# A change to a kernel

A Trainium2 kernel in raw Bass. Each change is traced through the code before it is run; then its result is given, and at the end why.

## The inputs

From the reference program:

~~~python
D_MODEL = 1024
BATCH = 1
SEQ = 512
DEPTH = 1
MIX_WIDTH = D_MODEL
GLA_HEADS = 4
GLA_DV = MIX_WIDTH // 2 // GLA_HEADS
GLA_DK = GLA_DV // 2
GLA_GATE_RANK = 16
GLA_GATE_NORM = 16.0
GLA_CHUNK = 64
SWA_HEAD_DIM = 64
SWA_Q_HEADS = MIX_WIDTH // 2 // SWA_HEAD_DIM
SWA_KV_HEADS = 2
SWA_BLOCK = 128
SWA_WINDOW = 128
REL_BUCKETS = 32
REL_MAX_DIST = 128
D_FF = 4 * D_MODEL
NORM_EPS = 1e-6
COL_SIZES = (
    GLA_HEADS * GLA_DK,
    GLA_HEADS * GLA_DK,
    GLA_HEADS * GLA_DV,
    GLA_HEADS * GLA_DV,
    2 * GLA_GATE_RANK,
    SWA_Q_HEADS * SWA_HEAD_DIM,
    SWA_KV_HEADS * SWA_HEAD_DIM,
    SWA_KV_HEADS * SWA_HEAD_DIM,
)
IN_COLS = int(sum(COL_SIZES))
SPLITS = [int(s) for s in np.cumsum(COL_SIZES)[:-1]]
DEPTH_2 = 2
HEAD_DIM = 64
Q_HEADS = 8
KV_HEADS = 2
GROUP = Q_HEADS // KV_HEADS
ATTN_WIDTH = Q_HEADS * HEAD_DIM
KV_WIDTH = KV_HEADS * HEAD_DIM
WINDOW = 128
BLOCK = 128
POOL_WIDTH = D_MODEL - ATTN_WIDTH
POOL_WINDOWS = (2, 4, 8, 16)
CONV_K = 31
def setup_inputs(seed=0):
    out = dict(first_inputs(seed))
    for name, value in second_inputs(seed + 1).items():
        if name != "x":
            out[name + "_2"] = value
    return out
def setup_inputs(seed=0):
    import zlib
    import numpy as np
    out = dict(_drawn_inputs(seed))
    spreads = {}
    factors = {'gla_norm': 2.888,
     'swa_sink': 64.0,
     'norm_mix_post': 2.937,
     'norm_mlp_pre': 10.244,
     'norm_mlp_post': 13.203,
     'a_sinks_2': 24.874,
     'c_dw_b_2': 15.511,
     'c_ln_b_2': 48.02,
     'pre_norm_2': 2.671,
     'post_norm_2': 11.351,
     'b_pool_scale_2': 3.141,
     'c_ln_g_2': 18.327}
    for name, (base, spread) in spreads.items():
        noise = np.random.default_rng([zlib.crc32(name.encode()), seed]).standard_normal(out[name].shape)
        drawn = base * np.exp(spread * noise) if base else spread * noise
        out[name] = __import__('jax').numpy.asarray(drawn.astype(out[name].dtype))
    for name, factor in factors.items():
        out[name] = (out[name] * factor).astype(out[name].dtype)
    return out
~~~

## The kernel

This version passes the check below. Parts that the changes do not touch are left out, as marked.

~~~python
import numpy as np
import concourse.bass as bass
from concourse import mybir
from contextlib import ExitStack
F32 = mybir.dt.float32
F32R = mybir.dt.float32r
I32 = mybir.dt.int32
ALU = mybir.AluOpType
ACT = mybir.ActivationFunctionType
AX = mybir.AxisListType
P = 128
TOK = 512
NBLK = TOK // P
D = 1024
KT = D // P
CW = 256
# ... lines 17 to 19 left out
QA, KA, VA, GA, ZA, QS, KS, WIN_COLS = 0, 256, 512, 1024, 1536, 1568, 2080, 2336
AQ, AKV, AGA, AU, AGB, AIN_COLS = 0, 512, 768, 1280, 1792, 2304
GLA_C = 64
# ... lines 23 to 26 left out
BAND1 = 3 * P
REPEAT = 16
BAND2 = 2 * P
# ... lines 30 to 36 stand in the diff
PE_TAPS = 16
PASSES = PE_TAPS // 4
Y_TAPS = 8
X_TAPS = TAPS - PE_TAPS - Y_TAPS
LAG = 2
SHIFTED = 4 * (PASSES - 1) + TOK
GLUW = CPAD + TOK
V_PRE1, V_POST1, V_PREM, V_POSTM, V_PRE2A, V_POST2A, V_PRE2B, V_POST2B = [8 * i for i in range(8)]
# ... lines 45 to 51 stand in the diff
def up_chunk(q, j):
    return N_UP + 4 * q + j
# ... lines 54 to 58 left out
        tiles += [(n, b, b, "D") for b in range(NBLK)]
    for q in range(4):
        for j in range(2):
            tiles += [(up_chunk(q, j), m, m, "D") for m in range(4)]
# ... lines 63 to 65 left out
    tiles += [(N_KV, m, m, "D") for m in range(2)]
    tiles += [(N_Q, m, (2, 3, 0, 1)[m], "D") for m in range(4)]
    for n in (N_U, N_GB):
        tiles += [(n, m, m % 2, "D") for m in range(4)]
    for n in (N_AO0, N_AO1):
        tiles += [(n, b, b, "D") for b in range(NBLK)]
# ... lines 72 to 77 left out
TILES = all_tiles()
TILE_AT = {(n, m): e for e, (n, m, _, _) in enumerate(TILES)}
# ... lines 80 to 88 left out
    return CW if n in (N_KV, N_GX, N_GY) else 2 * CW
# ... lines 90 to 103 left out
    hot = np.zeros((33, 512), np.float32)
    seen = n <= 128
    hot[bucket[seen], np.arange(511)[seen]] = 1.0
# ... lines 107 to 113 left out
    restart = np.broadcast_to((np.arange(TOK) % GLA_C != 0), (P, TOK))
# ... lines 115 to 121 left out
    bias = -slopes[None, :, None] * dist[:, None, :]
# ... lines 123 to 132 left out
        self.eng, self.sem, self.n, self.reg, self.per = eng, sem, 0, None, 0
    def link(self, ins):
        self.n += 1
        ins.then_inc(self.sem, 1)
        self.eng.wait_ge(self.sem, self.n if self.reg is None else self.reg * self.per + self.n)
# ... lines 138 to 142 left out
def block_kernel(nc, a, out):
    ctx = ExitStack()
    with ctx:
        top = [(nc.sbuf_base + 31) // 32 * 32]
        def at(name, shape, offset, dt=F32):
            return nc.alloc_sbuf_tensor_at(name, shape, dt, offset=offset)
        def sb(name, shape, dt=F32):
            size = 4 * int(np.prod(shape[1:]))
            t = at(name, shape, top[0], dt)
            top[0] += (size + 31) // 32 * 32
            return t
        def sem(name):
            return ctx.enter_context(nc.semaphore(name))
        bases = [top[0] + n * 4 * 2 * KT * CW for n in range(4)]
# ... lines 157 to 167 stand in the diff
        ident_ones = sb("ident_ones", [P, 2 * P])
        ident, ones = ident_ones[:, 0:P], ident_ones[:, P:2 * P]
        vec = sb("vec", [P, V_N])
        eps = sb("eps", [P, 1])
        arena = top[0]
# ... lines 173 to 184 left out
        va_tok = m1("va_tok", [P, NBLK, 512])
        ga = m1("ga", [P, 4, TOK])
        masks = m1("masks", [P, 2, P])
        restart = m1("restart", [P, TOK])
        zz = m1("zz", [32, TOK])
        gate_w = m1("gate_w", [32, 2, 256])
        decay = m1("decay", [P, 2, 2, NCH])
        late = m1.pos[0]
        sA = arena_alloc(late)
        bias1 = sA("bias1", [P, 8, BAND1])
# ... lines 195 to 197 left out
        v1 = sA("v1", [P, TOK])
        v1_tok = sA("v1_tok", [P, NBLK, P])
        lg1 = sA("lg1", [P, 2, 2, LGW])
        pT1 = sA("pT1", [P, 3 * 2 * P])
# ... lines 202 to 208 stand in the diff
        gx, gl, bb = sq[:, 0, :], sq[:, 1, :], sq_sum
        gA = arena_alloc(late)
        S = gA("S", [P, 2, 2, NCH, P])
        Am = gA("Am", [P, 6, TOK])
        x_tok = at("x_tok", [P, NBLK, D], arena)
        relw = at("relw", [33, 8], arena + 4 * NBLK * D)
# ... lines 215 to 220 stand in the diff
        zr = at("zr", [P, 2, TOK], arena + 92 * KB)
        zq = at("zq", [P, 2, TOK], arena + 96 * KB)
        eA = arena_alloc(arena + 4 * KT * TOK)
# ... lines 224 to 274 left out
        acc = ctx.enter_context(nc.psum_tensor("acc", [P, 4, 512], F32))
        psT = ctx.enter_context(nc.psum_tensor("psT", [P, 2, 512], F32))
        ps6 = ctx.enter_context(nc.psum_tensor("ps6", [P, 512], F32))
        ps7 = ctx.enter_context(nc.psum_tensor("ps7", [P, 512], F32))
# ... lines 279 to 282 left out
        relF_dram = nc.dram_tensor("relF_dram", [8, REPEAT, 512], F32, kind="Internal").ap()
        raw_ready = [sem("raw_ready0"), sem("raw_ready1")]
        hi_done = sem("hi_done")
        lo_done = sem("lo_done")
        tile_done = [sem("tile_done0"), sem("tile_done1")]
        evac_done = sem("evac_done")
        x_in = [sem(f"x_in{b}") for b in range(NBLK)]
        vec_in = sem("vec_in")
        vec_ps = sem("vec_ps")
        vec_done = sem("vec_done")
# ... lines 293 to 296 left out
        gatew_set = sem("gatew_set")
        relf_ps = sem("relf_ps")
        relf_sb = sem("relf_sb")
# ... lines 300 to 313 stand in the diff
        pool_step = sem("pool_step")
        kx_done = sem("kx_done")
# ... lines 316 to 324 left out
        pv_done = sem("pv_done")
# ... lines 326 to 333 stand in the diff
        bb_done = sem("bb_done")
# ... lines 335 to 416 left out
        def attention_unit(k, work):
            steps = [("qk", k)] if k < STEPS else []
            steps += [("transpose", k - 1)] if 1 <= k <= STEPS else []
            steps += [("softmax", k)] if k < STEPS else []
# ... lines 421 to 426 stand in the diff
                    ("evacuate", c + 1, 0), ("evacuate", c + 1, 1), ("split", c + 3),
                    ("tile", c + 2, 0), ("tile", c + 2, 1)]
        def mixer1_steps():
# ... lines 430 to 432 left out
            for c in (4, 5, 6, 7, 8):
                for m, half in enumerate(half_tiles(c)[:2 if c == 8 else 4]):
                    work = [half]
                    if m == 0 and c < 9:
# ... lines 437 to 444 stand in the diff
                        work.append((("gla_gate", "gla_decay", "gla_scaled")[(k - 4) % 3], (k - 4) // 3))
                    steps += attention_unit(k, work)
# ... lines 447 to 471 left out
        LG, PT, SM, SINK, BIAS = (lg1, lg2), (pT1, pT2), (sm1, sm2), (sink1, sink2), (bias1, bias2)
        OQ = (oq1, oq2)
# ... lines 474 to 479 stand in the diff
            return (4 if layer == 0 else 0) + hp
        STEPS_OF = (mixer1_steps(), mixer2_steps())
# ... lines 482 to 489 stand in the diff
                if isinstance(c, int) and c < 2:
                    return
                sp.wait_ge(lo_done, c - 1)
            def load(slot, w, n0, rows0=0, width=CW):
                rows = w[rows0:rows0 + D, :].rearrange("(k p) n -> p k n", p=P)
                for kk in (slice(0, KT // 2), slice(KT // 2, KT)):
# ... lines 496 to 514 stand in the diff
                for piece in ((1, 0) if n == N_O0 else (0, 1)):
                    kk = slice(4 * piece, 4 * piece + 4)
                    for at_, n0, width in parts:
                        sp.dma_start(wl[slot][:, kk, at_:at_ + width], rows[:, kk, n0:n0 + width])\
                          .then_inc(wraw[slot][piece], 16)
            def gain(dst, vector, arrived):
                sp.dma_start(dst, bass.AP(vector.tensor, vector.offset, [[0, P], [1, D]])).then_inc(arrived, 16)
# ... lines 522 to 597 left out
            for b in range(NBLK):
                sp.wait_ge(res_done, 3 * NBLK + b + 1)
                sp.dma_start(out[0, b * P:(b + 1) * P, :], rt[:, b, :]).then_inc(out_done, 16)
            sp.wait_ge(out_done, 16 * NBLK)
        @block.tensor
        def _(pe):
            def mm3(dst, hi, lo, x_hi, x_lo, first, last):
                pe.matmul(dst, hi, x_hi, start=first, stop=False)
                pe.matmul(dst, hi, x_lo, start=False, stop=False)
# ... lines 607 to 658 stand in the diff
                ks = range(KT) if half is None else range(4 * half, 4 * half + 4)
                if half == 1:
                    for k in ks:
                        last = mm3(acc[:, bank, :], *w_tiles(c % 2, k, j), act_hi[:, k, :], act_lo[:, k, :],
                                   False, k == KT - 1)
                    last.then_inc(tile_done[j], 1)
# ... lines 665 to 670 left out
                for k in ks:
                    if c == 3:
                        wh, wl = w_hi[:, 1, k, 0:P], w_lo[:, 1, k, 0:P]
                    else:
                        wh, wl = w_tiles(c % 2, k, j)
                    last = mm3(acc[:, bank, :], wh, wl, act_hi[:, k, :], act_lo[:, k, :], k == 0, k == KT - 1)
                    if c == 3 and k == KT - 2:
# ... lines 678 to 683 stand in the diff
                before_ = bank_before(e)
                if before_ is not None:
                    pe.wait_ge(evA_done if before_[0] == "A" else evD_done, before_[1])
            def token_tile(n, b, half, of=(act_hi, act_lo)):
                e, cols = TILE_AT[n, b], slice(0, chunk_width(n))
# ... lines 689 to 766 left out
            def gla_sum(h):
# ... lines 768 to 771 left out
                pe.matmul(sum_bank(h), ones[:, :], sq[:, h % 2, :], start=True, stop=True).then_inc(ogsum_done, 1)
            def ps6_free(layer, at):
                pvs, keys = 16 * layer + before(layer, at, "pv"), before(layer, at, "gla_keys")
                if pvs:
                    pe.wait_ge(oq_done, pvs)
# ... lines 777 to 806 stand in the diff
                        last = pe.transpose(ps7[:, b * P:(b + 1) * P], VT[layer][:, b * P:(b + 1) * P], ident[:, :])
# ... lines 808 to 851 left out
                elif what == "turn":
# ... lines 853 to 856 left out
                    ps7_free(layer, at)
# ... lines 858 to 869 stand in the diff
                        pe.wait_ge(mix1_in, 16 * MIX1_LOADS)
                        pe.wait_ge(evac_done, 7)
                    ps7_free(layer, at)
                    pe.matmul(ps7[:, :], gate_w[:, d, t * P:(t + 1) * P], zz[:, :], start=True, stop=True)\
                      .then_inc(gate_ps, 1)
                elif what == "gla_keys":
                    pe.wait_ge(ks_done, i + 1)
                    ps6_free(layer, at)
                    for b in range(NBLK):
                        last = pe.transpose(ps6[:, b * P:(b + 1) * P], bb[:, b * P:(b + 1) * P], ident[:, :])
# ... lines 880 to 886 stand in the diff
                        pe.wait_ge(S_done, 14)
                    for d in range(2):
                        dst = acc[:, 2:4, :] if d == 0 else psT
# ... lines 890 to 1067 left out
        def _(pool):
            chain = Chain(pool, pool_step)
            pool.memset(eps[:, :], EPS).then_inc(eps_set, 1)
            pool.wait_ge(eps_set, 1)
# ... lines 1072 to 1093 stand in the diff
                if what == "gla_scaled":
                    d, t = i % 2, i // 2
                    pool.wait_ge(evac_done, 10 + t)
                    pool.wait_ge(eb_done, i + 1)
                    if d == 0:
                        pool.wait_ge(enb_done, i + 1)
                        pool.tensor_tensor(kint(d, t), ka[:, t, :], gx[:, :], ALU.mult).then_inc(kint_done, 1)
# ... lines 1101 to 1109 left out
                elif what == "pool_window":
# ... lines 1111 to 1116 left out
                    src = uu[:, i, :]
                    for m in range(i + 1):
                        sh, lo = 1 << m, (2 << m) - 1
                        dst = wsum[:, m % 2, :]
                        chain.link(pool.tensor_tensor(dst[:, lo:], src[:, lo:], src[:, lo - sh:UPAD + TOK - sh], ALU.add))
# ... lines 1122 to 1129 stand in the diff
            pool.memset(uu[:, :, 0:UPAD], 0.0).then_inc(upad_set, 1)
            for step in STEPS_OF[1]:
                mixer_step_pool(1, step)
            pool.wait_ge(ob_done, 4)
            for slot in range(4):
                pool.memset(glu[:, slot, 0:CPAD], 0.0).then_inc(pad_set, 1)
# ... lines 1136 to 1143 left out
            for piece in range(2):
                kk, slot = slice(4 * piece, 4 * piece + 4), N_CO0 % 2
                pool.wait_ge(whi_done, piece_count(N_CO0, piece))
                pool.wait_ge(wlo_done, piece_count(N_CO0, piece) - 1)
                pool.tensor_tensor(wlr[slot][:, kk, :], wl[slot][:, kk, :], wh[slot][:, kk, :].bitcast(F32),
                                   ALU.subtract).then_inc(wlo_done, 1)
        @block.scalar
        def _(act):
            chain = Chain(act, act_step)
            def exp_ln_tables():
# ... lines 1154 to 1159 stand in the diff
            def split(c):
# ... lines 1161 to 1168 stand in the diff
                if isinstance(c, int) and c == 3:
# ... lines 1170 to 1193 stand in the diff
                    act.activation(act_hi[:, k, :], tensor[:, k, :], ACT.Copy).then_inc(act_hi_done, 1)
            def hi(n, piece):
                slot, kk, cols = n % 2, slice(4 * piece, 4 * piece + 4), slice(0, chunk_width(n))
                act.wait_ge(wraw[slot][piece], 16 * sum(chunk_dmas(q) for q in range(slot, n + 1, 2)))
                act.activation(wh[slot][:, kk, cols], wl[slot][:, kk, cols], ACT.Copy).then_inc(whi_done, 1)
# ... lines 1199 to 1246 left out
            def mixer_step_act(layer, step):
# ... lines 1248 to 1263 left out
                elif what == "softmax":
                    w = len(window(layer, i // 4)[0]) * P + 1
                    act.wait_ge(negmax_done, k + 1)
                    for j in range(2):
                        row = LG[layer][:, i % 2, j, 0:w]
                        act.activation(row, row, ACT.Exp, bias=SM[layer][:, i % 2, j, 1:2],
                                       accum_out=SM[layer][:, i % 2, j, 2:3]).then_inc(exp_done, 1)
                elif what == "transpose":
# ... lines 1272 to 1275 left out
                    act.activation(PT[layer][:, 0:w], psTf[:, 0:w], ACT.Copy).then_inc(pTs_done, 1)
                elif what == "turn":
                    o0 = o_tile(layer, 0)
# ... lines 1279 to 1288 stand in the diff
                    if i >= 1:
                        act.wait_ge(ks_done, i)
                    chain.link(act.activation(gl[:, :], gx[:, :], ACT.Abs))
                    chain.link(act.activation(gl[:, :], gl[:, :], ACT.Exp, scale=-1.0))
                    act.activation(gl[:, :], gl[:, :], ACT.Ln, bias=1.0).then_inc(ln_done, 1)
# ... lines 1294 to 1329 left out
            def head_scale(h):
                rr = (bb, eb)[h % 2]
                act.wait_ge(ogsum_done, h + 1)
                if h >= 2:
# ... lines 1334 to 1362 stand in the diff
            head_scale(3)
# ... lines 1364 to 1506 left out
        def _(dve):
            chain = Chain(dve, dve_step)
            c_par = 0
            def split(c):
                slot = (c if isinstance(c, int) else c_par) % 2
                cols = slice(0, P) if isinstance(c, int) and c == 3 else slice(0, CW)
# ... lines 1513 to 1527 stand in the diff
                    dve.tensor_tensor(act_lo[:, k, :], tensor[:, k, :], act_hi[:, k, :].bitcast(F32), ALU.subtract)\
# ... lines 1529 to 1536 stand in the diff
                    dst = (k1, v1)[j][:, :]
                elif c == 3:
                    dst = zz[:, :]
                elif c < 6:
                    if c == 4 and j == 0:
# ... lines 1542 to 1554 stand in the diff
                dve.tensor_tensor(wlr[slot][:, kk, cols], wl[slot][:, kk, cols], wh[slot][:, kk, cols].bitcast(F32),
                                  ALU.subtract).then_inc(wlo_done, 1)
# ... lines 1557 to 1619 left out
            def mixer_step_dve(layer, step):
# ... lines 1621 to 1626 left out
                elif what == "wtile":
                    if step[3:] != (0,):
                        m = step[2]
                        e = TILE_AT[i, m]
                        dst = {N_Q: q2[:, m, :], N_KV: (k2, v2)[m % 2][:, :], N_U: uu[:, m, UPAD:],
# ... lines 1632 to 1637 stand in the diff
                elif what == "softmax":
                    n, hp = i // 4, i % 4
# ... lines 1640 to 1642 left out
                    if i == 0 and layer == 0:
                        dve.wait_ge(bias1_in, 16 * (P // REPEAT))
# ... lines 1645 to 1709 left out
                elif what == "gla_dS":
# ... lines 1711 to 1713 left out
                    for m in range(NCH - 1):
                        for d in range(2):
# ... lines 1716 to 1720 left out
                            else:
                                dve.wait_ge(S_done, count - 1)
                                ins = dve.scalar_tensor_tensor(out=S[:, i, d, to, :], in0=S[:, i, d, n, :],
# ... lines 1724 to 1754 left out
                elif what == "pool_out":
                    lower_halves(o2, (0, 1, 2, 3), 2, 0)
                    for g in range(4):
                        dve.wait_ge(silu2_done, 1 + g)
                        dve.wait_ge(yb_ps, g + 1)
                        src = (ps6[:, :], ps7[:, :], psT[:, 0, :], psT[:, 1, :])[g]
                        dve.scalar_tensor_tensor(out=o2[:, 4 + g, :], in0=src, scalar=vec[:, V_PSC + g:V_PSC + g + 1],
                                                 in1=gb2[:, g, :], op0=ALU.mult, op1=ALU.mult).then_inc(ob_done, 1)
                        if g >= 1:
                            lower_halves(o2, (3 + g,), 2, 3 + g)
                    lower_halves(o2, (7,), 2, 7)
# ... lines 1766 to 1782 stand in the diff
            gla_normed(2)
# ... lines 1784 to 1865 left out
            def y_tap(t, i):
# ... lines 1867 to 1873 left out
                else:
                    dve.wait_ge(y_step, Y_TAPS * t + i)
                    ins = dve.scalar_tensor_tensor(out=sums, in0=src, scalar=scale, in1=sums, op0=ALU.mult, op1=ALU.add)
# ... lines 1877 to 1968 left out
    given.update(shapes=shape_constants(), onehot=t5_bucket_onehot(), alibi=alibi_band(),
                 vectors=vector_rows(given))
# ... lines 1971 to 1978 left out
~~~

## The check

Each version is built for the chip and then run in the instruction-level simulator with its race detector on. The run must end, and the outputs must be finite and agree with the reference within bounds. A version can fail by a data race, a semaphore race, a deadlock, NaN or inf, wrong values, a read of memory that it has not written, or a refusal by the build. The simulator fills memory that was never written with NaN and refuses most reads of bytes that still belong to an earlier tile. The race detector takes semaphore waits and drains, with what follows from them, as order. Queue order serves between TensorE's matmuls and transposes, except in the row-tile case below; on another engine it does not order a compute instruction's write after an earlier compute instruction's read, whatever the distance. It also counts as data races, when nothing orders them, two engines on one PSUM bank and 32-partition quadrant, reads included; two matmuls from different row tiles of one tiling mode into one bank and quadrant; and two Pool instructions in which different Q7 cores both read or both write the same 16 partitions, the cores being counted from each operand's start partition. A wait on an engine's compute instruction covers its earlier compute instructions. Most reads of SBUF or PSUM bytes last written under another tensor's name are refused, padding included.

## Change 1, to the kernel above

~~~diff
--- before.py
+++ after.py
@@ -30,7 +30,7 @@
 LGW = BAND1 + 1
 POOLW = (2, 4, 8, 16)
 BOUNDARY_FILL = 10
-PAIRED = 4
+HALF = 256
 UPAD = 16
 TAPS = 31
 CPAD = TAPS - 1
@@ -45,7 +45,7 @@
 V_DWB, V_LNG, V_LNB = 64, 72, 80
 V_PSC, V_GN, V_BF, V_BB, V_N = 88, 92, 93, 95, 97
 C_WIN, C_END = 0, 10
-E_END = 19
+E_END = 23
 N_O0, N_O1, N_UP, N_GA, N_KV, N_Q, N_U, N_GB = 0, 1, 2, 18, 19, 20, 21, 22
 N_AO0, N_AO1, N_GX, N_AB, N_GY, N_GZ, N_CO0, N_CO1 = 23, 24, 25, 26, 30, 31, 32, 33
 GATE_COLS = {N_GX: (0, 256), N_GY: (256, 256), N_GZ: (512, 512)}
@@ -157,11 +157,11 @@
         raw = sb("raw", [P, 2, KT, CW])
         w_hi = sb("w_hi", [P, 2, KT, CW], F32R)
         w_lo = sb("w_lo", [P, 2, KT, CW], F32R)
-        resid = sb("resid", [P, KT, TOK])
+        un1 = sb("un1", [P, NBLK, D])
         act_hi = sb("act_hi", [P, KT, TOK], F32R)
         act_lo = sb("act_lo", [P, KT, TOK], F32R)
         R_off = top[0]
-        R = sb("R", [P, TOK])
+        top[0] += 4 * TOK
         sq_off = top[0]
         sq = sb("sq", [P, 2, TOK])
         sq_sum = sb("sq_sum", [P, TOK])
@@ -202,7 +202,6 @@
         sm1 = sA("sm1", [P, 2, 2, 4])
         oq1 = sA("oq1", [P, 4, P])
         sink1 = sA("sink1", [P, 8])
-        vaf = sA("vaf", [P, 2, TOK])
         qdec_f = sA("qdec_f", [P, 2, TOK])
         kint_f = sA("kint_f", [P, 2, TOK])
         eb = sA("eb", [P, TOK])
@@ -215,6 +214,8 @@
         hot = at("hot", [33, 512], arena + 4 * NBLK * D + 32)
         relF = at("relF", [8, 512], arena + 4 * NBLK * D + 32 + 2048)
         vec_rows = at("vec_rows", [V_N, P], arena + 4 * NBLK * D + 32 + 4096)
+        gain_row = at("gain_row", [1, D], arena + 4 * NBLK * D + 32 + 4096 + 512)
+        st1 = at("st1", [P, NBLK, 2], arena + 4 * NBLK * D + 32 + 8192 + 512)
         KB = 1024
         hid_hi = at("hid_hi", [P, KT, TOK], arena + 60 * KB, F32R)
         hid_lo = at("hid_lo", [P, KT, TOK], arena + 76 * KB, F32R)
@@ -300,14 +301,17 @@
         relf_out = sem("relf_out")
         bias1_in = sem("bias1_in")
         mix1_in = sem("mix1_in")
+        gain1_in = sem("gain1_in")
+        gain1_ps = sem("gain1_ps")
+        ss1_done = sem("ss1_done")
+        rs1_done = sem("rs1_done")
+        un1_done = sem("un1_done")
         xT_done = sem("xT_done")
-        resid_done = sem("resid_done")
+        first_hi = sem("first_hi")
+        first_lo = sem("first_lo")
+        vtile_done = sem("vtile_done")
         act_hi_done = sem("act_hi_done")
         act_lo_done = sem("act_lo_done")
-        sq_done = sem("sq_done")
-        sqsum_done = sem("sqsum_done")
-        rsum_done = sem("rsum_done")
-        r_done = sem("r_done")
         eps_set = sem("eps_set")
         dve_step = sem("dve_step")
         act_step = sem("act_step")
@@ -326,8 +330,6 @@
         oq_done = sem("oq_done")
         oT_done = sem("oT_done")
         o_done = sem("o_done")
-        vaT_done = sem("vaT_done")
-        vatok_done = sem("vatok_done")
         gate_ps = sem("gate_ps")
         gx_done = sem("gx_done")
         ln_done = sem("ln_done")
@@ -421,6 +423,8 @@
             steps += [("turn", (k - 2) // 4)] if k >= 5 and k % 4 == 1 else []
             return steps + work + ([("pv", k - 1)] if 1 <= k <= STEPS else [])
         def half_tiles(c):
+            if c in (6, 7):
+                return [("vtile", c, b) for b in range(NBLK)]
             return [("tile", c, j, h) for j in range(2) for h in range(2)]
         def first_steps(c):
             return [("pair", c), ("evacuate", c, 0), ("evacuate", c, 1), ("split", c + 2),
@@ -437,8 +441,6 @@
                         work.insert(0, ("split_hi", c + 1))
                     if m == 1 and c < 9:
                         work.insert(0, ("split_lo", c + 1))
-                    if c in (6, 7) and m % 2:
-                        work.append(("gla_values", 2 * (c - 6) + m // 2))
                     if k >= 8 and k % 3 == 2:
                         work.insert(0, ("gla_keys", (k - 8) // 3))
                     if 4 <= k <= 15:
@@ -474,6 +476,8 @@
         QH, KH, KX, VT, VTOK, OO = (qs1, q2), (k1, k2), (k1x, k2x), (v1, v2), (v1_tok, v2_tok), (o1, o2)
         def gla_bank(h):
             return (psT[:, 0, :], psT[:, 1, :], acc[:, 2, :], acc[:, 3, :])[h]
+        def first_bank(b, g):
+            return acc[:, 2 + g, :] if b == 1 else (ps6, ps7)[g][:, :]
         def sum_bank(h):
             return (ps6[:, :], ps7[:, :], psT[:, 0, :], psT[:, 1, :])[h]
         def o_tile(layer, hp):
@@ -482,8 +486,17 @@
         def before(layer, at, what):
             return sum(step[0] == what for step in STEPS_OF[layer][:at])
         def mixer_tile(c, j):
-            e = 2 * c + j if c < 3 else (6 if c == 3 else 2 * c - 1 + j)
+            if c in (6, 7):
+                return 11 + 4 * (c - 6) + j, j % 2
+            e = 2 * c + j if c < 3 else (6 if c == 3 else 2 * c - 1 + j + (4 if c > 7 else 0))
             return e, 2 + j if c == 1 else (0 if c == 3 else j)
+        def channel_tiles(c):
+            return c + 1 if c < 6 else (6 if c < 8 else c - 1)
+        def slot_read(eng, c):
+            if c in (6, 7):
+                eng.wait_ge(vtile_done, NBLK * (c - 5))
+            else:
+                eng.wait_ge(tile_done[1], channel_tiles(c))
         @block.sync
         def _(sp):
             def wait_slot(c):
@@ -496,19 +509,42 @@
                     sp.dma_start(raw[:, slot, kk, 0:width], rows[:, kk, bass.ds(n0, width)])\
                       .then_inc(raw_ready[slot], 16)
             w_in, w_out, w_up, w_down = a["w_in"][0], a["w_out"][0], a["w_up"][0], a["w_down"][0]
-            for c, n0 in enumerate((QS, QS + CW, KS, ZA, QA, KA, VA, VA + CW, GA, GA + CW)):
+            rows1 = w_in.rearrange("(k p) n -> p k n", p=P)
+            def load_x(b):
+                sp.dma_start(x_tok[:, b, :], a["x"][0, b * P:(b + 1) * P, :]).then_inc(x_in[b], 16)
+            load_x(0)
+            load_x(1)
+            for kk in (slice(0, KT // 2), slice(KT // 2, KT)):
+                for slot in range(2):
+                    sp.dma_start(raw[:, slot, kk, :], rows1[:, kk, QS + CW * slot:QS + CW * (slot + 1)])\
+                      .then_inc(raw_ready[slot], 16)
+            load_x(2)
+            load_x(3)
+            sp.wait_ge(relf_sb, 1)
+            sp.dma_start(relF_dram, relF[:, :].rearrange("h (r n) -> h r n", r=1).to_broadcast([8, REPEAT, TOK]))\
+              .then_inc(relf_out, 16)
+            sp.wait_ge(relf_out, 16)
+            for group in range(P // REPEAT):
+                sp.dma_start(bias1[group * REPEAT:(group + 1) * REPEAT, :, :],
+                             bass.AP(relF_dram.tensor, P - 1 - group * REPEAT,
+                                     [[TOK - 1, REPEAT], [REPEAT * TOK, 8], [1, BAND1]])).then_inc(bias1_in, 16)
+            sp.dma_start(sink1[:, :], bass.AP(a["swa_sink"].tensor, 0, [[0, P], [1, 8]])).then_inc(mix1_in, 16)
+            sp.dma_start(masks[:, :, :], a["shapes"][:, 2 * P:4 * P].rearrange("p (d n) -> p d n", d=2))\
+              .then_inc(mix1_in, 16)
+            sp.dma_start(restart[:, :], a["shapes"][:, 4 * P:4 * P + TOK]).then_inc(mix1_in, 16)
+            sp.wait_ge(gatew_set, 1)
+            sp.dma_start(gate_w[0:16, 0, :], a["w_gate_up_fwd"][0]).then_inc(mix1_in, 16)
+            sp.dma_start(gate_w[16:32, 1, :], a["w_gate_up_bwd"][0]).then_inc(mix1_in, 16)
+            for c, n0 in enumerate((KS, ZA, QA, KA, VA, VA + CW, GA, GA + CW), 2):
                 wait_slot(c)
                 load(c % 2, w_in, n0, 0, P if n0 == ZA else CW)
-                if c == 0:
-                    for b in range(NBLK):
-                        sp.dma_start(x_tok[:, b, :], a["x"][0, b * P:(b + 1) * P, :]).then_inc(x_in[b], 16)
             c_in, a_in = a["c_w_in_2"][0], a["a_w_in_2"][0]
             def load_chunk(n, w, parts, rows0=0):
                 slot = n % 2
                 if n == N_O0:
                     sp.wait_ge(lo_done, C_END)
                 elif n == N_O1:
-                    sp.wait_ge(tile_done[1], C_END)
+                    slot_read(sp, C_END - 1)
                 else:
                     sp.wait_ge(wtile_done, CHUNK_END[n - 2])
                 rows = w[rows0:rows0 + D, :].rearrange("(k p) n -> p k n", p=P)
@@ -607,52 +643,46 @@
                 return pe.matmul(dst, lo, x_hi, start=False, stop=last)
             def w_tiles(slot, k, j):
                 return w_hi[:, slot, k, j * P:(j + 1) * P], w_lo[:, slot, k, j * P:(j + 1) * P]
-            def project_pair(c, e, n, order=range(KT), between={}):
-                if e:
-                    pe.wait_ge(evac_done, e)
-                order = list(order)
-                def part(i, k, s):
-                    if i == 0:
-                        pe.wait_ge(lo_done, c + s + 1)
-                    if s == 0 or i >= PAIRED:
-                        pe.wait_ge(act_lo_done, 8 * n + i + 1)
-                    for j in range(2):
-                        last = mm3(acc[:, 2 * s + j, :], *w_tiles((c + s) % 2, k, j),
-                                   act_hi[:, k, :], act_lo[:, k, :], i == 0, i == KT - 1)
-                        if i == KT - 1:
-                            last.then_inc(tile_done[j], 1)
-                for i in range(PAIRED):
-                    if i in between:
-                        between[i]()
-                    for s in range(2):
-                        part(i, order[i], s)
-                for s in range(2):
-                    if PAIRED + s in between:
-                        between[PAIRED + s]()
-                    for i in range(PAIRED, KT):
-                        part(i, order[i], s)
+            def project_queries():
+                for half in range(2):
+                    cols = slice(HALF * half, HALF * half + HALF)
+                    pe.wait_ge(act_lo_done, 4 * half + 4)
+                    for kh, s in ((0, 0), (0, 1), (1, 0), (1, 1)) if half == 0 else ((0, 0), (1, 0), (0, 1), (1, 1)):
+                        if half == 0:
+                            pe.wait_ge(lo_done if kh else first_lo, s + 1)
+                        for j in range(2):
+                            for k in range(4 * kh, 4 * kh + 4):
+                                last = mm3(acc[:, 2 * s + j, cols], *w_tiles(s, k, j),
+                                           act_hi[:, k, cols], act_lo[:, k, cols], k == 0, k == KT - 1)
+                            if half and kh:
+                                last.then_inc(tile_done[j], 1)
+                        if half == 0 and (kh, s) == (0, 1):
+                            turn_first(2)
+                    if half == 0:
+                        turn_first(3)
             pe.wait_ge(const_in, 16)
-            for b in range(NBLK):
-                pe.wait_ge(x_in[b], 16)
-                for g in range(2):
-                    m = 2 * b + g
-                    if m >= 4:
-                        pe.wait_ge(resid_done, m - 3)
-                    for k in range(4):
-                        last = pe.transpose(acc[:, m % 4, k * P:(k + 1) * P],
-                                            x_tok[:, b, (4 * g + k) * P:(4 * g + k + 1) * P], ident[:, :])
-                    last.then_inc(xT_done, 1)
-                if b == 0:
-                    pe.wait_ge(vec_in, 16)
-                    pe.transpose(ps7[:, 0:V_N], vec_rows[:, :], ident[0:V_N, 0:V_N]).then_inc(vec_ps, 1)
+            pe.wait_ge(gain1_in, 16)
+            for g in range(2):
+                last = pe.matmul(psT[:, g, :], ones[0:1, :], gain_row[:, 512 * g:512 * g + 512], start=True, stop=True)
+            last.then_inc(gain1_ps, 1)
+            pe.wait_ge(vec_in, 16)
+            pe.transpose(acc[:, 0, 0:V_N], vec_rows[:, :], ident[0:V_N, 0:V_N]).then_inc(vec_ps, 1)
             pe.wait_ge(rel_in, 2 * 16)
             pe.wait_ge(gatew_set, 1)
-            pe.matmul(ps6[0:8, :], relw[:, :], hot[:, :], start=True, stop=True).then_inc(relf_ps, 1)
-            def token_sums(n):
-                pe.wait_ge(sqsum_done, 7 * (n + 1))
-                pe.matmul(ps7[:, :], ones[:, :], sq_sum[:, :], start=True, stop=False)
-                pe.wait_ge(sq_done, 8 * (n + 1))
-                pe.matmul(ps7[:, :], ones[:, :], sq[:, 1, :], start=False, stop=True).then_inc(rsum_done, 1)
+            pe.matmul(acc[0:8, 1, :], relw[:, :], hot[:, :], start=True, stop=True).then_inc(relf_ps, 1)
+            def turn_first(b):
+                pe.wait_ge(un1_done, b + 1)
+                if b >= 2:
+                    pe.wait_ge(act_lo_done, 2 * (b - (1 if b == 3 else 2)) + 2)
+                for g in range(2):
+                    for k in range(4):
+                        last = pe.transpose(first_bank(b, g)[:, k * P:(k + 1) * P],
+                                            un1[:, b, (4 * g + k) * P:(4 * g + k + 1) * P], ident[:, :])
+                    last.then_inc(xT_done, 1)
+            turn_first(0)
+            turn_first(1)
+            pe.wait_ge(vec_done, 1)
+            pe.wait_ge(relf_sb, 1)
             last_in_bank = {}
             def mixer_tile_pe(c, j, half=None):
                 e, bank = mixer_tile(c, j)
@@ -678,6 +708,16 @@
                         last.then_inc(tile_done[0], 1)
                 if half is None:
                     last.then_inc(tile_done[j], 1)
+            def value_tile(c, b):
+                e, bank = mixer_tile(c, b)
+                if b == 0:
+                    pe.wait_ge(lo_done, c + 1)
+                pe.wait_ge(evac_done, last_in_bank[bank] + 1)
+                last_in_bank[bank] = e
+                for k in range(KT):
+                    last = mm3(acc[:, bank, 0:CW], act_hi[:, k, b * P:(b + 1) * P], act_lo[:, k, b * P:(b + 1) * P],
+                               w_hi[:, c % 2, k, :], w_lo[:, c % 2, k, :], k == 0, k == KT - 1)
+                last.then_inc(vtile_done, 1)
             def weights(n, piece):
                 pe.wait_ge(wlo_done, piece_count(n, piece))
             def bank_free(e):
@@ -777,30 +817,28 @@
                 if keys:
                     pe.wait_ge(kst_done, keys)
             def ps7_free(layer, at):
-                turns, values = 4 * layer + before(layer, at, "turn"), before(layer, at, "gla_values")
+                turns = 4 * layer + before(layer, at, "turn")
                 gates = before(layer, at, "gla_gate")
                 pe.wait_ge(vtok_done, layer + 1)
                 if turns:
                     pe.wait_ge(o_done, turns)
-                if values:
-                    pe.wait_ge(vatok_done, values)
                 if gates:
                     pe.wait_ge(gx_done, gates)
             def mixer_step_pe(layer, step, at):
                 what, i = step[0], step[1]
                 if what == "tile":
                     mixer_tile_pe(*step[1:])
+                elif what == "vtile":
+                    value_tile(i, step[2])
                 elif what == "wtile":
                     for half in step[3:] or (0, 1):
                         channel_tile(i, step[2], half)
                 elif what == "pair":
-                    pe.wait_ge(resid_done, KT)
-                    project_pair(i, 0, 0, between={PAIRED: lambda: token_sums(0)})
+                    project_queries()
                     last_in_bank.update({0: 0, 1: 1})
                 elif what == "keys_values":
                     if layer == 0:
                         pe.wait_ge(evac_done, 6)
-                        pe.wait_ge(r_done, 1)
                     else:
                         pe.wait_ge(evD_done, evacs_before(TILE_AT[N_KV, 1], "D") + 1)
                     for b in range(NBLK):
@@ -858,12 +896,6 @@
                     for hp in range(4):
                         last = pe.transpose(ps7[:, hp * P:(hp + 1) * P], OQ[layer][:, hp, :], ident[:, :])
                     last.then_inc(oT_done, 1)
-                elif what == "gla_values":
-                    pe.wait_ge(evac_done, mixer_tile(6 + i // 2, i % 2)[0] + 1)
-                    ps7_free(layer, at)
-                    for b in range(NBLK):
-                        last = pe.transpose(ps7[:, b * P:(b + 1) * P], vaf[:, i % 2, b * P:(b + 1) * P], ident[:, :])
-                    last.then_inc(vaT_done, 1)
                 elif what == "gla_gate":
                     d, t = i % 2, i // 2
                     if i == 0:
@@ -880,7 +912,7 @@
                     last.then_inc(kT_done, 1)
                 elif what == "gla_dS":
                     pe.wait_ge(kst_done, 4)
-                    pe.wait_ge(vatok_done, 4)
+                    pe.wait_ge(evac_done, mixer_tile(7, NBLK - 1)[0] + 1)
                     pe.wait_ge(pTs_done, STEPS)
                     pe.wait_ge(logits_done, STEPS)
                     if i == 1:
@@ -1072,22 +1104,11 @@
             chain.link(pool.memset(relw[32:33, :], -1e30))
             pool.memset(gate_w[:, :, :], 0.0).then_inc(gatew_set, 1)
             pool.wait_ge(gatew_set, 1)
-            def sum_squares(n):
-                for k in range(KT - 1):
-                    pool.wait_ge(sq_done, 8 * n + k + 1)
-                    if k == 0:
-                        if n >= 1:
-                            pool.wait_ge(rsum_done, n)
-                        pool.tensor_copy(sq_sum[:, :], sq[:, k % 2, :]).then_inc(sqsum_done, 1)
-                    else:
-                        pool.wait_ge(sqsum_done, 7 * n + k)
-                        pool.tensor_tensor(sq_sum[:, :], sq_sum[:, :], sq[:, k % 2, :], ALU.add)\
-                            .then_inc(sqsum_done, 1)
-            def split(c):
-                pool.wait_ge(hi_done, c + 1)
-                pool.wait_ge(lo_done, c)
-                pool.tensor_tensor(w_lo[:, c % 2, :, :], raw[:, c % 2, :, :], w_hi[:, c % 2, :, :].bitcast(F32),
-                                   ALU.subtract).then_inc(lo_done, 1)
+            def first_lower(piece, slot):
+                kk = slice(4 * piece, 4 * piece + 4)
+                pool.wait_ge((first_hi, hi_done)[piece], slot + 1)
+                pool.tensor_tensor(w_lo[:, slot, kk, :], raw[:, slot, kk, :], w_hi[:, slot, kk, :].bitcast(F32),
+                                   ALU.subtract).then_inc((first_lo, lo_done)[piece], 1)
             def mixer_step_pool(layer, step):
                 what, i = step[0], step[1]
                 k = 16 * layer + i
@@ -1122,8 +1143,9 @@
                         src = dst
                     pool.tensor_tensor(src[:, UPAD:UPAD + 16], src[:, UPAD:UPAD + 16], wcnt[:, i, :], ALU.mult)\
                         .then_inc(wsum_done, 1)
-            split(1)
-            sum_squares(0)
+            for piece in range(2):
+                for slot in range(2):
+                    first_lower(piece, slot)
             for step in STEPS_OF[0]:
                 mixer_step_pool(0, step)
             pool.wait_ge(wtile_done, CHUNK_END[N_GA - 1])
@@ -1154,6 +1176,7 @@
                 nc.scalar.preload_act_table_set("natural_log_exp_and_others")
             exp_ln_tables()
             act.dma_start(ident_ones[:, :], a["shapes"][:, 0:2 * P]).then_inc(const_in, 16)
+            act.dma_start(gain_row[:, :], a["norm_mix_pre"][0:1, :]).then_inc(gain1_in, 16)
             act.dma_start(vec_rows[:, :], a["vectors"]).then_inc(vec_in, 16)
             act.dma_start(relw[0:32, :], a["rel_bias"]).then_inc(rel_in, 16)
             act.dma_start(hot[:, :], a["onehot"]).then_inc(rel_in, 16)
@@ -1161,8 +1184,7 @@
                 slot = (c if isinstance(c, int) else c_par) % 2
                 if isinstance(c, int):
                     act.wait_ge(raw_ready[slot], 32 * (c // 2 + 1))
-                    if c >= 2:
-                        act.wait_ge(tile_done[1], c - 1)
+                    slot_read(act, c - 2)
                 else:
                     act.wait_ge(raw_ready[slot], c * 16 + 16 * (2 - slot))
                     act.wait_ge(tile_done[1], c - 1)
@@ -1170,24 +1192,26 @@
                     act.activation(w_hi[:, slot, :, 0:P], raw[:, slot, :, 0:P], ACT.Copy).then_inc(hi_done, 1)
                 else:
                     act.activation(w_hi[:, slot, :, :], raw[:, slot, :, :], ACT.Copy).then_inc(hi_done, 1)
-            def square(n, k, src):
-                if k >= 2 or (k == 0 and n >= 1):
-                    act.wait_ge(sqsum_done, 7 * n + max(k - 1, 0))
-                elif n >= 1:
-                    act.wait_ge(rsum_done, n)
-                act.activation(sq[:, k % 2, :], src, ACT.Square).then_inc(sq_done, 1)
-            def token_scale(n):
-                act.wait_ge(rsum_done, n + 1)
-                chain.link(act.activation(R[:, :], ps7[:, :], ACT.Ln, bias=eps[:, 0:1], scale=1.0 / D))
-                act.activation(R[:, :], R[:, :], ACT.Exp, scale=-0.5).then_inc(r_done, 1)
-            def first_boundary():
-                for k in range(KT):
-                    act.wait_ge(resid_done, KT)
-                    if k == 0:
-                        split(1)
-                    act.activation(act_hi[:, k, :], resid[:, k, :], ACT.Copy, scale=vec[:, V_PRE1 + k:V_PRE1 + k + 1])\
-                       .then_inc(act_hi_done, 1)
-                    square(0, k, resid[:, k, :])
+            def first_scale(b):
+                act.wait_ge(x_in[b], 16)
+                if b:
+                    act.wait_ge(rs1_done, b)
+                act.activation(un1[:, b, :], x_tok[:, b, :], ACT.Square, accum_out=st1[:, b, 0:1]).then_inc(ss1_done, 1)
+                act.wait_ge(ss1_done, b + 1)
+                if b == 0:
+                    act.wait_ge(eps_set, 1)
+                chain.link(act.activation(st1[:, b, 1:2], st1[:, b, 0:1], ACT.Ln, bias=eps[:, 0:1], scale=1.0 / D))
+                act.activation(st1[:, b, 1:2], st1[:, b, 1:2], ACT.Exp, scale=-0.5).then_inc(rs1_done, 1)
+            def first_upper(piece, slot):
+                kk = slice(4 * piece, 4 * piece + 4)
+                act.wait_ge(raw_ready[slot], 16 * (piece + 1))
+                act.activation(w_hi[:, slot, kk, :], raw[:, slot, kk, :], ACT.Copy)\
+                   .then_inc((first_hi, hi_done)[piece], 1)
+            def first_turned(b):
+                for g in range(2):
+                    act.wait_ge(xT_done, 2 * b + g + 1)
+                    act.activation(act_hi[:, 4 * g:4 * g + 4, b * P:(b + 1) * P],
+                                   first_bank(b, g).rearrange("p (k n) -> p k n", k=4), ACT.Copy).then_inc(act_hi_done, 1)
             def halves(tensor, order, wait):
                 for k in order:
                     wait(act, k)
@@ -1279,10 +1303,6 @@
                     act.wait_ge(oT_done, 4 * layer + i + 1)
                     act.activation(OO[layer][:, o0:o0 + 4, i * P:(i + 1) * P],
                                    ps7[:, :].rearrange("p (h n) -> p h n", h=4), ACT.Copy).then_inc(o_done, 1)
-                elif what == "gla_values":
-                    act.wait_ge(vaT_done, i + 1)
-                    act.activation(va_tok[:, :, i * P:(i + 1) * P], ps7[:, :].rearrange("p (b n) -> p b n", b=NBLK),
-                                   ACT.Copy).then_inc(vatok_done, 1)
                 elif what == "gla_gate":
                     d, t = i % 2, i // 2
                     act.wait_ge(gx_done, i + 1)
@@ -1334,29 +1354,18 @@
                     act.wait_ge(on_done, h - 1)
                 chain.link(act.activation(rr[:, :], sum_bank(h), ACT.Ln, bias=eps[:, 0:1], scale=1.0 / P))
                 act.activation(rr[:, :], rr[:, :], ACT.Exp, scale=-0.5).then_inc(rr_done, 1)
-            split(0)
-            act.wait_ge(vec_ps, 1)
-            act.activation(vec[:, :], ps7[:, 0:V_N], ACT.Copy).then_inc(vec_done, 1)
-            act.wait_ge(vec_done, 1)
-            first_boundary()
-            act.wait_ge(relf_ps, 1)
-            act.activation(relF[:, :], ps6[0:8, :], ACT.Copy).then_inc(relf_sb, 1)
-            act.wait_ge(relf_sb, 1)
-            act.dma_start(relF_dram, relF[:, :].rearrange("h (r n) -> h r n", r=1).to_broadcast([8, REPEAT, TOK]))\
-               .then_inc(relf_out, 16)
-            act.wait_ge(relf_out, 16)
-            for group in range(P // REPEAT):
-                act.dma_start(bias1[group * REPEAT:(group + 1) * REPEAT, :, :],
-                              bass.AP(relF_dram.tensor, P - 1 - group * REPEAT,
-                                      [[TOK - 1, REPEAT], [REPEAT * TOK, 8], [1, BAND1]])).then_inc(bias1_in, 16)
-            act.dma_start(sink1[:, :], bass.AP(a["swa_sink"].tensor, 0, [[0, P], [1, 8]])).then_inc(mix1_in, 16)
-            act.dma_start(masks[:, :, :], a["shapes"][:, 2 * P:4 * P].rearrange("p (d n) -> p d n", d=2))\
-               .then_inc(mix1_in, 16)
-            act.dma_start(restart[:, :], a["shapes"][:, 4 * P:4 * P + TOK]).then_inc(mix1_in, 16)
-            act.wait_ge(gatew_set, 1)
-            act.dma_start(gate_w[0:16, 0, :], a["w_gate_up_fwd"][0]).then_inc(mix1_in, 16)
-            act.dma_start(gate_w[16:32, 1, :], a["w_gate_up_bwd"][0]).then_inc(mix1_in, 16)
-            token_scale(0)
+            first_scale(0)
+            first_scale(1)
+            first_upper(0, 0)
+            first_turned(0)
+            first_upper(0, 1)
+            first_turned(1)
+            first_scale(2)
+            first_upper(1, 0)
+            first_upper(1, 1)
+            first_scale(3)
+            first_turned(2)
+            first_turned(3)
             for step in STEPS_OF[0]:
                 mixer_step_act(0, step)
             head_scale(2)
@@ -1513,15 +1522,13 @@
                 dve.wait_ge(hi_done, c + 1)
                 dve.tensor_tensor(w_lo[:, slot, :, cols], raw[:, slot, :, cols],
                                   w_hi[:, slot, :, cols].bitcast(F32), ALU.subtract).then_inc(lo_done, 1)
-            def evac_scaled(c, j, bank, dst, rows=P):
-                dve.wait_ge(tile_done[j], c + 1)
-                dve.tensor_tensor(dst, acc[0:rows, bank, :], R[0:rows, :], ALU.mult).then_inc(evac_done, 1)
-            def lo_of_scaled(n, k, gain):
-                dve.wait_ge(act_hi_done, 8 * n + k + 1)
-                dve.scalar_tensor_tensor(out=act_lo[:, k, :], in0=resid[:, k, :],
-                                         scalar=vec[:, gain + k:gain + k + 1],
-                                         in1=act_hi[:, k, :].bitcast(F32), op0=ALU.mult, op1=ALU.subtract)\
-                   .then_inc(act_lo_done, 1)
+            def evacuate(c, j, bank, dst, rows=P):
+                if c in (6, 7):
+                    dve.wait_ge(vtile_done, NBLK * (c - 6) + j + 1)
+                    dve.tensor_copy(dst, acc[:, bank, 0:CW]).then_inc(evac_done, 1)
+                else:
+                    dve.wait_ge(tile_done[j], channel_tiles(c))
+                    dve.tensor_copy(dst, acc[0:rows, bank, :]).then_inc(evac_done, 1)
             def lower_halves(tensor, order, n, first):
                 for m, k in enumerate(order):
                     dve.wait_ge(act_hi_done, 8 * n + first + m + 1)
@@ -1529,8 +1536,6 @@
                        .then_inc(act_lo_done, 1)
             def mixer_tile_dve(c, j):
                 e, bank = mixer_tile(c, j)
-                if c == 0 and j == 0:
-                    dve.wait_ge(r_done, 1)
                 if c < 2:
                     dst = qs1[:, 2 * c + j, :]
                 elif c == 2:
@@ -1542,13 +1547,10 @@
                         dve.wait_ge(relf_out, 16)
                     dst = (qa, ka)[c - 4][:, j, :]
                 elif c < 8:
-                    h = 2 * (c - 6) + j
-                    if h >= 2:
-                        dve.wait_ge(vaT_done, h - 1)
-                    dst = vaf[:, h % 2, :]
+                    dst = va_tok[:, j, CW * (c - 6):CW * (c - 5)]
                 else:
                     dst = ga[:, 2 * (c - 8) + j, :]
-                evac_scaled(c, j, bank, dst, 32 if c == 3 else P)
+                evacuate(c, j, bank, dst, 32 if c == 3 else P)
             def lo(n, piece):
                 slot, kk, cols = n % 2, slice(4 * piece, 4 * piece + 4), slice(0, chunk_width(n))
                 dve.wait_ge(whi_done, piece_count(n, piece))
@@ -1632,6 +1634,8 @@
                                N_GB: gb2[:, m, :]}[i]
                         dve.wait_ge(wtile_done, e + 1)
                         dve.tensor_copy(dst, acc[:, TILES[e][2], :]).then_inc(evD_done, 1)
+                elif what == "vtile":
+                    mixer_tile_dve(step[1], step[2])
                 elif what in ("tile", "evacuate"):
                     if step[3:] != (0,):
                         mixer_tile_dve(step[1], step[2])
@@ -1766,17 +1770,33 @@
             def gla_normed(h):
                 dve.wait_ge(rr_done, h + 1)
                 dve.tensor_tensor(o1[:, h, :], o1[:, h, :], (bb, eb)[h % 2][:, :], ALU.mult).then_inc(on_done, 1)
-            split(0)
-            for m in range(2 * NBLK):
-                b, g = m // 2, m % 2
-                dve.wait_ge(xT_done, m + 1)
-                dve.tensor_copy(resid[:, 4 * g:4 * g + 4, b * P:(b + 1) * P],
-                                acc[:, m % 4, :].rearrange("p (k n) -> p k n", k=4)).then_inc(resid_done, 1)
-            dve.wait_ge(vec_done, 1)
-            dve.wait_ge(resid_done, KT)
-            for k in range(KT - 1):
-                lo_of_scaled(0, k, V_PRE1)
-            lo_of_scaled(0, KT - 1, V_PRE1)
+            def first_normed(b):
+                dve.wait_ge(rs1_done, b + 1)
+                if b == 0:
+                    dve.wait_ge(gain1_ps, 1)
+                dve.scalar_tensor_tensor(out=un1[:, b, :], in0=x_tok[:, b, :], scalar=st1[:, b, 1:2],
+                                         in1=psT[:, :, :].rearrange("p g n -> p (g n)"), op0=ALU.mult, op1=ALU.mult)\
+                   .then_inc(un1_done, 1)
+            def first_lo_turned(b):
+                for g in range(2):
+                    dve.wait_ge(act_hi_done, 2 * b + g + 1)
+                    act_cols = slice(b * P, (b + 1) * P)
+                    dve.tensor_tensor(act_lo[:, 4 * g:4 * g + 4, act_cols],
+                                      first_bank(b, g).rearrange("p (k n) -> p k n", k=4),
+                                      act_hi[:, 4 * g:4 * g + 4, act_cols].bitcast(F32), ALU.subtract)\
+                       .then_inc(act_lo_done, 1)
+            dve.wait_ge(vec_ps, 1)
+            dve.tensor_copy(vec[:, :], acc[:, 0, 0:V_N]).then_inc(vec_done, 1)
+            dve.wait_ge(relf_ps, 1)
+            dve.tensor_copy(relF[:, :], acc[0:8, 1, :]).then_inc(relf_sb, 1)
+            first_normed(0)
+            first_normed(1)
+            first_lo_turned(0)
+            first_lo_turned(1)
+            first_normed(2)
+            first_normed(3)
+            first_lo_turned(2)
+            first_lo_turned(3)
             for step in STEPS_OF[0]:
                 mixer_step_dve(0, step)
             gla_normed(1)
~~~

### Trace

1. Hunks in order.
- Constants: `HALF = 256` replaces `PAIRED`; `E_END` goes from 19 to 23.
- SBUF: `resid` becomes `un1` [P,4,1024], the same 16 KiB. `R` becomes a bare 2 KiB gap and `vaf` goes. `gain_row` and `st1` are placed after `vec_rows`.
- Semaphores: `gain1_*`, `ss1_done`, `rs1_done`, `un1_done`, `first_hi`, `first_lo` and `vtile_done` are new. The resid, square, R and va ones go.
- Steps: c = 6, 7 become four `vtile`s each. `first_bank`, `mixer_tile`, `channel_tiles` and `slot_read` are added or changed.
- SP: x and the first weights interleave by piece; the relF, bias, mask and gate DMAs move here from ACT.
- PE: `project_queries`, gain broadcast in psT, `turn_first` in ps6/ps7 and acc 2/3, `value_tile`.
- Pool: `first_lower`. ACT: `first_scale`, `first_upper`, `first_turned`. DVE: `first_normed`, `first_lo_turned`, unscaled `evacuate`.

2. Evacuation counts. c = 0..2 give e 0..5, c = 3 gives 6, c = 4 and 5 give 7..10. c = 6 gives `11 + j` = 11..14 and c = 7 gives 15..18. c = 8 gives 2·8−1+4 = 19, 20 and c = 9 gives 21, 22. The total is 23 = `E_END`. `gla_dS` waits for `evac_done` 18+1 = 19, the last value tile.

3. `tile_done[1]` reaches 6 after c = 5, stays there through 6 and 7, and reaches 7 and 8 at c = 8 and 9. `channel_tiles` gives c+1, then 6, then c−1, which agrees. `split(8)` waits `slot_read(act, 6)`, vtile_done ≥ 4; `split(9)` waits for ≥ 8; N_O1 waits `slot_read(sp, 9)`, tile_done[1] ≥ 8. Reachable.

4. `gain_row` starts at arena+16384+4640 and takes 4096 bytes, ending at +8736. `st1` starts at 32+8192+512 = +8736. They touch without overlap. Whether the m1 buffers that SP now loads early (`masks`, `restart`) clear `x_tok` and `st1` depends on the omitted allocation lines; this stays unsettled. `gate_w` was already cleared early in the passing code.

5. First scale. ACT writes `un1` as scratch with the sum in `st1[:, b, 0:1]`, waits `ss1_done` b+1, then runs Ln through `chain.link`, then Exp into `rs1_done`. DVE waits `rs1_done` b+1 before overwriting `un1`. `eps_set` precedes Ln. The gain operand in psT comes from a K=1 matmul over `ones[0:1, :]`, and `gain1_ps` is waited. DVE takes just one PSUM tensor input there, as the Trainium skill's PSUM page allows. Closed.

6. Do the turning banks collide? b = 0 uses ps6/ps7, b = 1 acc 2/3, and b = 2, 3 ps6/ps7. `turn_first(2)` waits act_lo_done ≥ 2, both reads of b = 0. `turn_first(3)` waits 2·(3−1)+2 = 6, the reads of b = 2. DVE reads a bank only after the `act_hi_done` of that same bank, so ACT has left it. acc 0 and 1 carry vec and relF; PE waits `vec_done` and `relf_sb` before projecting. acc 2/3 are released by act_lo_done ≥ 4.

7. `project_queries`. Half 0 writes columns 0:256 of banks 0..3 and all groups close at kh = 1. Half 1 starts on columns 256:512 and `start` clears the bank's bits, yet the half 0 sums are complete and their data stays. The `tile_done[j]` increments come at half 1, kh 1, s = 0 then 1, matching `channel_tiles` 1 and 2. Half 1 needs act_lo_done 8, which is 4 blocks times 2.

8. Is there a cycle? ACT does `first_scale(2)` after `first_turned(1)`, then the second pieces, then `first_scale(3)`. DVE's `first_normed(3)` needs only rs1_done 4, and `first_lo_turned(2)` follows. PE's half 0 needs first_lo 1, 2 and lo_done 1, 2 from Pool, fed by `first_hi` and `hi_done` in the order ACT issues them. No cycle appears.

9. Does mixing Pool and DVE increments on `lo_done` race? Pool supplies 1 and 2. DVE's c = 2 waits hi_done ≥ 3, whose ACT instruction waits tile_done[1] ≥ 1, and PE gave that after waiting lo_done ≥ 2. Ordered.

10. First weight pieces. SP issues, without any wait between:
`for kk in (slice(0, KT // 2), slice(KT // 2, KT)):` / `for slot in range(2):` / `.then_inc(raw_ready[slot], 16)`.
For slot 0 that is DMA A (k 0..3) and DMA B (k 4..7), both adding 16 to `raw_ready[0]`; slot 1 has the same pair. ACT's `first_upper(0, 0)` executes `act.wait_ge(raw_ready[slot], 16 * (piece + 1))`, which is ≥ 16, and then reads `raw[:, 0, 0:4, :]`.

11. Can the 16 come from anything but DMA A? The Trainium skill's DMA page says the up to 16 engines of a DMA finish independently, each adding 1, that completion is not FIFO per issuing engine, and that with two DMAs in flight on one semaphore a wait for the first's count can pass on the second's early completions. B is issued with no wait on A's completion, and nothing holds it until ACT has passed the wait. So some of A's and some of B's increments can make 16 while part of piece 0 has not landed.

12. Does another wait close this? Before `first_upper(0, 0)` ACT has waited `x_in[0]` and `x_in[1]`, whose DMAs are issued ahead of A and say nothing about it. Pool's `first_lower(0, 0)` waits only `first_hi`. The old `split` waited 32·(c//2+1), the total of both pieces, which is sound for piece 0 as well. `wraw[slot][piece]` gives every later piece its own semaphore, and `x_in` has one per block; `raw_ready` does not. Piece 1's wait for 32 is sound. The suspicion stands, on slots 0 and 1.

13. Value tiles. `act_hi[:, k, b*P:(b+1)*P]` is stationary and `w_hi[:, c % 2, k, :]` moves 256 columns, giving tokens by channels into `acc[:, b % 2, 0:CW]`. PE waits for the bank's former evacuation (e 9, 10 for c = 6). DVE waits vtile_done 4(c−6)+j+1 and copies into `va_tok[:, j, CW*(c-6):CW*(c-5)]`, the layout the transposes gave. The values are sound.

14. Slot reuse. SP's c = 2 load waits lo_done ≥ 1, Pool's piece 1 of slot 0, which covers its earlier piece and, through `hi_done`, ACT's reads.

15. Weighing: counts, banks and arithmetic close, and the unseen layout in step 4 is a minor doubt. The one fault is the wait for 16 on `raw_ready[slot]` with two unordered DMAs behind it, met near the start on every schedule. The forecast is a semaphore race; the unordered read of `raw` is its consequence.

Verdict before the run: it fails with a semaphore race (chance of passing: 12 in 100).

### Result

The version failed with a semaphore race.

~~~text
SemaphoreRace: Activation (I-6172) waits for semaphore $100 raw_ready0 >= 16, which can be met by SP (I-148) (incremented it to 16) and also by SP (I-150) (incremented it to 32): on hardware the wait may pass after either.
~~~

## Trying a fix

Steps 10 to 12 found it: the message's `raw_ready0` >= 16 on Activation is `first_upper(0, 0)`, and SP's I-148 and I-150 are likely DMAs A and B. Slot 1 has the same slip. A repair needs a separate semaphore per slot for piece 0, with later totals lowered by 16.

~~~diff
--- before.py
+++ after.py
@@ -308,4 +308,5 @@
         un1_done = sem("un1_done")
         xT_done = sem("xT_done")
+        first_raw = [sem("first_raw0"), sem("first_raw1")]
         first_hi = sem("first_hi")
         first_lo = sem("first_lo")
@@ -515,8 +516,8 @@
             load_x(0)
             load_x(1)
-            for kk in (slice(0, KT // 2), slice(KT // 2, KT)):
+            for kk, arrived in ((slice(0, KT // 2), first_raw), (slice(KT // 2, KT), raw_ready)):
                 for slot in range(2):
                     sp.dma_start(raw[:, slot, kk, :], rows1[:, kk, QS + CW * slot:QS + CW * (slot + 1)])\
-                      .then_inc(raw_ready[slot], 16)
+                      .then_inc(arrived[slot], 16)
             load_x(2)
             load_x(3)
@@ -1184,8 +1185,8 @@
                 slot = (c if isinstance(c, int) else c_par) % 2
                 if isinstance(c, int):
-                    act.wait_ge(raw_ready[slot], 32 * (c // 2 + 1))
+                    act.wait_ge(raw_ready[slot], 32 * (c // 2) + 16)
                     slot_read(act, c - 2)
                 else:
-                    act.wait_ge(raw_ready[slot], c * 16 + 16 * (2 - slot))
+                    act.wait_ge(raw_ready[slot], c * 16 + 16 * (1 - slot))
                     act.wait_ge(tile_done[1], c - 1)
                 if isinstance(c, int) and c == 3:
@@ -1205,5 +1206,5 @@
             def first_upper(piece, slot):
                 kk = slice(4 * piece, 4 * piece + 4)
-                act.wait_ge(raw_ready[slot], 16 * (piece + 1))
+                act.wait_ge((first_raw, raw_ready)[piece][slot], 16)
                 act.activation(w_hi[:, slot, kk, :], raw[:, slot, kk, :], ACT.Copy)\
                    .then_inc((first_hi, hi_done)[piece], 1)
~~~

Each first wait now has one DMA behind it. `raw_ready` holds 16 after piece 1 and gains 32 per later chunk, so `split(2)` needs 48 and `split(8)` 144. The c = 2 and 3 loads follow `lo_done` 1 and 2, hence the waits for 16. Two semaphores are added. An unseen waiter on the old totals would deadlock, and the early mask loads or another hidden fault could still fail; neither looks likely. Chance of passing: 74 in 100.

The patched version passed the check.

The run confirms that separate semaphores remove the race in the check; the patched version was not run on a chip. The patch cures the fault and gives up none of the overlap between the pieces. The changed count in `split`'s branch for a `c` that is not an integer is not proven: no printed call reaches it. Making SP wait for piece 0 before it issues piece 1 would also serve, at the cost of that overlap.

## Why change 1 failed

The rule that decides the case is in the Trainium skill's DMA page: a DMA's engines finish independently, so two DMAs in flight on one semaphore can fill each other's count. Before the change, `load` also brought each chunk in two pieces, but `split` waited for `32 * (c // 2 + 1)`, the full sum.

A chip could be harmed: ACT may copy parts of `raw[:, slot, 0:4, :]` that have not landed. The page reports stale reads from this pattern on trn2; for this kernel, not run.

The trace in hindsight. Steps 10 to 12 decided it. The message names slot 0 alone; slot 1 has the same lines.

One clause of step 12 is too wide: `wraw[slot][piece]` does not serve every later piece, for `load` at c = 2 to 9 still adds both pieces to `raw_ready[slot]`, which is sound because `split` waits for the full count. The counts are right on recount: `E_END` 23, the `tile_done[1]` targets 6, 7 and 8, `act_lo_done` 2, 6 and 8, and `gain_row` ending at +8736 all hold.

Step 4 left the placement of `masks` and `restart` against `x_tok` and `st1` open, since the allocation lines are left out. The patched version keeps those addresses and the order of SP's loads and passes, which settles it for the check. The same pass supports the cycle, bank and value-tile steps there.

To carry over. When a load is split so that a consumer starts after the first piece, check whether both pieces increment one semaphore with no wait between their issues: a wait for less than the total can be met by the later DMA, so each piece needs its own semaphore, or the second must be ordered after the first's completion or after the consumer's wait, or the consumer must wait for the full count.
